# A change to a kernel

A Trainium2 kernel in raw Bass. Each change is traced through the code before it is run; then its result is given, and at the end why.

## The inputs

From the reference program:

~~~python
D_MODEL = 1024
BATCH = 1
SEQ = 1024
DEPTH = 1
CHUNK = 64
Q_BLOCK = 128
SGU_CHUNK = 128
HEAD_DIM = 64
D_ATTN = D_MODEL // 2
N_ATTN_HEADS = D_ATTN // HEAD_DIM
D_SGU = D_MODEL // 2
SGU_GROUP_DIM = 64
N_SGU_GROUPS = D_SGU // SGU_GROUP_DIM
D_MIX = D_ATTN + D_SGU
D_IN = 3 * D_ATTN + N_ATTN_HEADS + 2 * D_SGU
D_FF = -(-8 * D_MODEL // (3 * 256)) * 256
EPS = 1e-6
D_MIX_2 = D_MODEL
SC_WIDTH = D_MIX_2 // 4
SC_GROUPS = 4
SC_KERNEL = 3
GDN_WIDTH = D_MIX_2 // 2
GDN_HEADS = 4
GDN_HEAD_DIM = GDN_WIDTH // GDN_HEADS
GDN_CONV = 4
GDN_CHUNK = 64
SB_WIDTH = D_MIX_2 - SC_WIDTH - GDN_WIDTH
SB_HEADS = 4
SB_HEAD_DIM = SB_WIDTH // SB_HEADS
SB_BLOCK = 128
D_FF_2 = 256 * ((8 * D_MODEL // 3 + 255) // 256)
FFN_CONV = 3
NORM_EPS = 1e-6
SPLIT_SIZES = (SC_WIDTH, SC_WIDTH, SC_WIDTH,
               GDN_WIDTH, GDN_WIDTH, GDN_WIDTH, GDN_WIDTH, GDN_HEADS, GDN_HEADS,
               SB_WIDTH, SB_WIDTH, SB_WIDTH)
_drawn_inputs = setup_inputs
def setup_inputs(seed=0):
    out = dict(first_inputs(seed))
    for name, value in second_inputs(seed + 1).items():
        if name != "x":
            out[name + "_2"] = value
    return out
def setup_inputs(seed=0):
    import zlib
    import numpy as np
    out = dict(_drawn_inputs(seed))
    spreads = {}
    factors = {'sgu_ln_g': 3.972,
     'sgu_ln_b': 8.0,
     'w_gdn_norm_2': 8.0,
     'w_norm_ffn_2': 4.312,
     'w_norm_final_2': 2.784}
    for name, (base, spread) in spreads.items():
        noise = np.random.default_rng([zlib.crc32(name.encode()), seed]).standard_normal(out[name].shape)
        drawn = base * np.exp(spread * noise) if base else spread * noise
        out[name] = __import__('jax').numpy.asarray(drawn.astype(out[name].dtype))
    for name, factor in factors.items():
        out[name] = (out[name] * factor).astype(out[name].dtype)
    return out
~~~

## The kernel

This version passes the check below. Parts that the changes do not touch are left out, as marked.

~~~python
from contextlib import ExitStack
import concourse.bass as bass
from concourse import mybir
ALU = mybir.AluOpType
ACT = mybir.ActivationFunctionType
AX = mybir.AxisListType.X
F32 = mybir.dt.float32
F32R = mybir.dt.float32r
P = 128
S = 1024
D = 1024
NT = S // P
KD = D // P
HALF = 512
# ... lines 15 to 19 left out
RING = 4
FF = 2816
FI = FF // 256
HA = 8
# ... lines 24 to 27 left out
def setup(nc, ctx, a):
    m = Machine()
    m.nc, m.ctx, m.a = nc, ctx, a
    m.at = lambda name, shape, off, dt=F32: nc.alloc_sbuf_tensor_at(name, shape, dt, offset=BASE + int(off * KB))
    m.psum = [ctx.enter_context(nc.psum_tensor(f"bank{b}", [P, HALF], F32)) for b in range(NB)]
    m.xt_hi = m.at("xt_hi", [P, KD, S], 32, F32R)
    m.xt_lo = m.at("xt_lo", [P, KD, S], 64, F32R)
    m.w_raw = m.at("w_raw", [P, RING, HALF], 96)
    m.w_hi = m.at("w_hi", [P, RING, HALF], 104, F32R)
    m.w_lo = m.at("w_lo", [P, RING, HALF], 112, F32R)
    m.ident = m.at("ident", [P, P], 200)
# ... lines 39 to 42 left out
    m.eps = m.at("eps", [P, 1], 206.0625)
    m.loaded = [ctx.enter_context(nc.semaphore(f"slice_loaded{u}")) for u in range(RING)]
    m.hi_done = ctx.enter_context(nc.semaphore("slice_hi_done"))
    m.split = ctx.enter_context(nc.semaphore("slice_split"))
    m.used = ctx.enter_context(nc.semaphore("slice_used"))
    m.slices = 0
    m.norms = m.turns = 0
# ... lines 50 to 56 stand in the diff
    m.norm_hi = m.sem("norm_hi")
    m.norm_lo = m.sem("norm_lo")
    m.dve_step = m.sem("dve_step")
    m.act_step = m.sem("act_step")
    m.dve_steps = m.act_steps = 0
    return m
ROW = {"mix_norm_g": 0, "out_norm_g": 8, "ffn_norm_g": 16, "w_norm_mix_2": 24, "w_norm_ffn_2": 32,
       "b_s": 40, "w_sconv_2": 48, "w_gdn_conv_2": 54, "w_gdn_norm_2": 102}
# ... lines 65 to 103 stand in the diff
        if name == "dve":
            m.dve_steps += 1
            n = m.dve_steps
        else:
            m.act_steps += 1
            n = m.act_steps
        ins.then_inc(sem, 1)
        eng.wait_ge(sem, n)
    return step
def chunk_products(m, pe, base, chunk, token_major, wait_bank=None):
    for k in range(KD):
        u = k % RING
        pe.wait_ge(m.split, base + k + 1)
        for b in range(NB):
            if k == 0 and wait_bank is not None:
                wait_bank(b)
            if token_major:
                col, tok = slice(0, HALF), slice(b * P, (b + 1) * P)
                pairs = [(m.xt_hi, m.w_hi), (m.xt_hi, m.w_lo), (m.xt_lo, m.w_hi)]
                pairs = [(x[:, k, tok], w[:, u, col]) for x, w in pairs]
            else:
                h, n = b // 4, b % 4
                col, tok = slice(n * P, (n + 1) * P), slice(h * HALF, (h + 1) * HALF)
                pairs = [(m.w_hi, m.xt_hi), (m.w_hi, m.xt_lo), (m.w_lo, m.xt_hi)]
                pairs = [(w[:, u, col], x[:, k, tok]) for w, x in pairs]
            for i, (lhs, rhs) in enumerate(pairs):
                mm = pe.matmul(m.psum[b][:, :], lhs, rhs, start=k == 0 and i == 0, stop=k == KD - 1 and i == 2)
            if b == NB - 1:
                mm.then_inc(m.used, 1)
            elif k == KD - 1:
                mm.then_inc(m.bank_done, 1)
def wait_chunk_bank(m, eng, base, chunk, b):
    if b == NB - 1:
# ... lines 137 to 170 stand in the diff
                act.activation(m.xt_hi[:, k, h * HALF:(h + 1) * HALF], m.psum[i % NB][:, :], ACT.Identity,
# ... lines 172 to 180 stand in the diff
                ins.then_inc(m.norm_scaled, 1)
            for i in range(2 * KD):
                h, k = i // KD, i % KD
                dve.wait_ge(m.norm_hi, 16 * turns + i + 1)
                tok = slice(h * HALF, (h + 1) * HALF)
                dve.scalar_tensor_tensor(m.xt_lo[:, k, tok], m.psum[i % NB][:, :],
                                         m.cols[:, gcol + k:gcol + k + 1], m.xt_hi[:, k, tok].bitcast(F32),
                                         ALU.mult, ALU.subtract).then_inc(m.norm_lo, 1)
        @block.tensor
        def _(pe):
            for i in range(2 * KD):
                h, k = i // KD, i % KD
                if k == 0:
                    pe.wait_ge(m.norm_scaled, NT * turns + 4 * (h + 1))
                if i >= NB:
                    pe.wait_ge(m.norm_lo, 16 * turns + i + 1 - NB)
                for j in range(4):
                    mm = pe.transpose(m.psum[i % NB][:, j * P:(j + 1) * P],
                                      dst(4 * h + j, k * P, (k + 1) * P), m.ident[:, :])
                mm.then_inc(m.norm_turned, 1)
    m.norms += 1
    m.turns += 1
def start_stage(m, x_sb, w_s_raw, w_sT):
    nc, a = m.nc, m.a
    rows = m.at("vector_rows", [P, 3, P], 176)
    in_x, in_rows = m.sem("in_x"), m.sem("in_rows")
    made, masked, turned, cols_done = m.sem("made"), m.sem("masked"), m.sem("vec_turned"), m.sem("cols_done")
    in_ws = m.sem("in_ws")
# ... lines 209 to 214 stand in the diff
                v = a[name]
                flat = v.rearrange("a b -> (a b)") if len(v.shape) == 2 else v.rearrange("a b c -> (a b c)")
                n = flat.shape[0] // P
                sp.dma_start(rows[ROW[name]:ROW[name] + n, 0, :],
                             flat.rearrange("(r p) -> r p", p=P)).then_inc(in_rows, 16)
            f = a["w_ffn_conv_2"].rearrange("a b c -> (a b c)").rearrange("(r p) -> r p", p=P)
# ... lines 221 to 228 stand in the diff
            pool.memset(m.ident[:, :], 0.0).then_inc(made, 1)
            pool.memset(m.causal[:, :], 0.0).then_inc(made, 1)
            pool.memset(m.sel[:, :, :], 0.0).then_inc(made, 1)
            pool.memset(m.zero[:, :], 0.0).then_inc(made, 1)
            pool.memset(m.eps[:, :], EPS).then_inc(made, 1)
# ... lines 234 to 236 left out
            pool.affine_select(out=m.ident[:, :], in_=m.ident[:, :], compare_op=ALU.not_equal, fill=1.0,
# ... lines 238 to 244 left out
        def _(pe):
            pe.wait_ge(masked, 3)
            pe.wait_ge(in_rows, 16 * 11)
            for j in range(3):
                mm = pe.transpose(m.psum[0][:, j * P:(j + 1) * P], rows[:, j, :], m.ident[:, :])
            mm.then_inc(turned, 1)
            pe.wait_ge(in_ws, 16)
            for g in range(8):
                mm = pe.transpose(m.psum[1 + g // 4][:, (g % 4) * P:(g % 4 + 1) * P], w_s_raw[:, g, :], m.ident[:, :])
            mm.then_inc(turned, 1)
        @block.vector
        def _(dve):
            dve.wait_ge(turned, 1)
            dve.wait_ge(made, 7)
            dve.tensor_copy(m.cols[:, 0:ROWS1], m.psum[0][:, 0:ROWS1]).then_inc(cols_done, 1)
            dve.tensor_copy(m.cols[:, COL_FFC:COL_FFC + 88], m.psum[0][:, P:P + 88]).then_inc(cols_done, 1)
            dve.tensor_copy(m.cols[:, COL_FFC + 88:COL_FFC + 132], m.psum[0][:, 2 * P:2 * P + 44]).then_inc(cols_done, 1)
            dve.wait_ge(turned, 2)
            for c in range(2):
                dve.tensor_copy(w_sT[:, 4 * c:4 * c + 4, :],
                                m.psum[1 + c][:, :].rearrange("p (g i) -> p g i", g=4)).then_inc(cols_done, 1)
            dve.wait_ge(cols_done, 5)
            dve.memset(w_sT[64:P, :, 0:64], 0.0).then_inc(cols_done, 1)
            dve.wait_ge(cols_done, 6)
def proj1_stage(m, zu, zv, v, q, k_, sp_f, csum):
    nc, a = m.nc, m.a
    base, c0 = m.slices, m.chunks
# ... lines 272 to 277 left out
    in_small, evac, f_split, f_done = m.sem("in_small"), m.sem("p1_evac"), m.sem("f_split"), m.sem("f_done")
    sp_done, lnr, stat_done, f_evac = m.sem("softplus_done"), m.sem("ln_rstd_done"), m.sem("ln_stat"), m.sem("f_evac")
    cols = [1544, 1544 + 512, 1024, 0, 512]
    with nc.Block() as block:
        @block.sync
        def _(sp):
            sp.dma_start(wf[:, :, :], w[:, 1536:1544].rearrange("(k p) n -> p k n", p=P)).then_inc(in_small, 16)
            sp.dma_start(bf[:, :], a["b_f"].rearrange("a h -> h a")).then_inc(in_small, 16)
            sp.dma_start(lng[:, :], a["sgu_ln_g"].to_broadcast([P, 512])).then_inc(in_small, 16)
            sp.dma_start(lnb[:, :], a["sgu_ln_b"].to_broadcast([P, 512])).then_inc(in_small, 16)
            for c, col in enumerate(cols):
                load_slices(m, sp, base, 8 * c, 8, lambda j, u: (
                    m.w_raw[:, u, :], w[bass.ds((j * RING + u) * P, P), col:col + HALF]))
            sp.wait_ge(in_small, 64)
        @block.gpsimd
        def _(pool):
            pool.wait_ge(in_small, 64)
# ... lines 295 to 301 stand in the diff
            for h in range(2):
                tok = slice(h * HALF, (h + 1) * HALF)
# ... lines 304 to 308 left out
            for c in range(5):
# ... lines 310 to 314 left out
                chunk_products(m, pe, base + 8 * c, c0 + c, c < 3, wait_bank)
        @block.scalar
        def _(act):
            act.wait_ge(in_small, 64)
            for h in range(2):
                act.wait_ge(f_done, h + 1)
                act.activation(sp_f[:, 0, h * HALF:(h + 1) * HALF], m.psum[h][0:8, :], ACT.Identity,
                               bias=bf[:, 0:1]).then_inc(f_evac, 1)
# ... lines 323 to 327 left out
            for c in range(3):
                for b in range(NB):
                    wait_chunk_bank(m, act, base + 8 * c, c0 + c, b)
                    if c == 2:
                        ins = act.activation(v[:, b, :], m.psum[b][:, :], ACT.Copy)
                    else:
                        ins = act.activation((zu, zv)[c][:, b, :], m.psum[b][:, :], ACT.Gelu)
# ... lines 335 to 339 left out
        def _(dve):
# ... lines 341 to 352 left out
            for t in range(NT):
# ... lines 354 to 356 left out
                step(dve.tensor_tensor(zv[:, t, :], zv[:, t, :], lnb[:, :], ALU.add))
            for c in range(2):
                for b in range(NB):
                    wait_chunk_bank(m, dve, base + 8 * (3 + c), c0 + 3 + c, b)
                    h, n = b // 4, b % 4
                    dve.tensor_scalar((q, k_)[c][:, n, h * HALF:(h + 1) * HALF], m.psum[b][:, :],
                                      (DH ** -0.5, 1.0)[c], None, ALU.mult).then_inc(evac, 1)
    m.slices += 40
    m.chunks += 5
# ... lines 366 to 376 stand in the diff
    pta, ptd, pv, outd = m.sem("probs_t_act"), m.sem("probs_t_dve"), m.sem("pv"), m.sem("attn_out")
    cbp, cbs, mxs, nms = m.sem("c_bcast"), m.sem("c_rows_done"), m.sem("max_done"), m.sem("neg_max_done")
    def bank1(u):
        return sum(1 for x in units[:u + 1] if x[1] >= 4)
    with nc.Block() as block:
        @block.tensor
        def _(pe):
            for g in range(8):
                pe.matmul(m.psum[g][:, :], w_sT[:, g, :], zv[:, :, g * 64:(g + 1) * 64],
# ... lines 386 to 392 stand in the diff
                        pe.wait_ge(sgu_out, 8)
                    for c in range(2):
# ... lines 395 to 406 left out
            def turn(u):
                h, i = units[u]
                pe.wait_ge(expd, u + 1)
                if u:
                    pe.wait_ge(pta, u)
                    if bank1(u - 1):
# ... lines 413 to 419 stand in the diff
                pe.wait_ge(pta, u + 1)
                if i >= 4:
# ... lines 422 to 424 left out
                for j in range(i + 1):
                    mm = pe.matmul(m.psum[6][:, 64 * (u % 2):64 * (u % 2) + 64], pt[:, u % 2, j, :],
# ... lines 427 to 435 stand in the diff
            values(NU - 1)
        @block.vector
        def _(dve):
            for g in range(8):
                dve.wait_ge(sgu, g + 1)
                dve.scalar_tensor_tensor(gated[:, :, g * 64:(g + 1) * 64],
                                         m.psum[g][:, :].rearrange("p (c d) -> p c d", c=NT),
                                         m.cols[:, ROW["b_s"] + g:ROW["b_s"] + g + 1],
# ... lines 444 to 450 stand in the diff
                    dve.wait_ge(cbs, 2 * h + 2)
                    dve.tensor_tensor(cbd[:, :, :], cb[:, :].rearrange("p (t n) -> p t n", n=P),
                                      m.causal[:, :].unsqueeze(1).to_broadcast([P, NT, P]), ALU.add).then_inc(m.dve_step, 1)
                    m.dve_steps += 1
# ... lines 455 to 465 stand in the diff
                dve.wait_ge(mxs, nmx[0])
                parts = [(c, min(i * P, c + HALF)) for c in range(0, i * P, HALF)]
# ... lines 468 to 474 stand in the diff
                    dve.wait_ge(mxs, nmx[0])
                dve.tensor_scalar(nm[:, u:u + 1], mx[:, u:u + 1], -1.0, None, ALU.mult).then_inc(scored, 1)
            def second_bank(u):
                h, i = units[u]
                if i >= 4:
                    dve.wait_ge(turned, u + 1)
# ... lines 481 to 484 left out
            def out(u):
                h, i = units[u]
# ... lines 487 to 489 left out
                dve.tensor_scalar(attn[:, i, h * DH:(h + 1) * DH], m.psum[6][:, 64 * (u % 2):64 * (u % 2) + 64],
                                  rl[:, u:u + 1], None, ALU.mult).then_inc(outd, 1)
            step = in_turn(m, dve, "dve")
# ... lines 493 to 501 stand in the diff
            out(NU - 1)
        @block.scalar
        def _(act):
            def turned_probs(u):
                h, i = units[u]
                act.wait_ge(turned, u + 1)
# ... lines 508 to 510 left out
                act.activation(pt[:, u % 2, 0:n, :], m.psum[4][:, 0:n * P].rearrange("p (j n) -> p j n", n=P),
                               ACT.Copy).then_inc(pta, 1)
# ... lines 513 to 519 stand in the diff
            turned_probs(NU - 1)
def out_proj_stage(m, w, x_sb, load_x=None):
    nc = m.nc
    base, c0 = m.slices, m.chunks
    n = m.chunks
    evac = m.sem(f"out_evac{n}")
    in_x = m.sem(f"out_x{n}") if load_x is not None else None
    with nc.Block() as block:
        @block.sync
        def _(sp):
            for c in range(2):
                load_slices(m, sp, base, 8 * c, 8, lambda j, u: (
                    m.w_raw[:, u, :], w[bass.ds((j * RING + u) * P, P), c * HALF:(c + 1) * HALF]))
                if c == 0 and load_x is not None:
                    for t in range(NT):
# ... lines 535 to 541 stand in the diff
                chunk_products(m, pe, base + 8 * c, c0 + c, True,
                               (lambda b: pe.wait_ge(evac, 8 * (c - 1) + b + 1)) if c else None)
        @block.vector
        def _(dve):
            if load_x is not None:
                dve.wait_ge(in_x, 16 * NT)
            for c in range(2):
                for b in range(NB):
                    wait_chunk_bank(m, dve, base + 8 * c, c0 + c, b)
                    xs = x_sb[:, b, c * HALF:(c + 1) * HALF]
# ... lines 552 to 557 stand in the diff
    PAD = 2
    raw = m.at("hidden_raw" + tag, [P, 4, PAD + S], 152)
    hid_hi = m.at("hidden_hi" + tag, [P, 2, S], 169, F32R)
    hid_lo = m.at("hidden_lo" + tag, [P, 2, S], 177, F32R)
    mix = m.at("hidden" + tag, [P, 4, S], 0)
    up_v = w_up.rearrange("k (s n) -> k s n", s=2)
    ev_a, ev_d, dn_done, dn_ev = (m.sem(n + tag) for n in ("gate_read", "up_read", "down_done", "down_read"))
    hid, hid_a, acted, sig, tap = (m.sem(n + tag) for n in ("hidden_done", "hidden_hi_done", "hidden_prod", "silu_done", "tap_done"))
    GU, DN = 8, 4
# ... lines 567 to 574 stand in the diff
                                 up_v[k * P:(k + 1) * P, :, bass.ds(i * 256, 256)]).then_inc(m.loaded[u], 16)
            def down_slices(first, i):
                for u in range(DN):
# ... lines 578 to 591 stand in the diff
                for k in range(KD):
                    u = k % RING
                    pe.wait_ge(m.split, first + k + 1)
                    for b in range(NB):
                        if k == 0 and wait_bank is not None:
                            wait_bank(b)
                        h, j, s = b // 4, (b // 2) % 2, b % 2
                        col, tok = slice((2 * s + j) * P, (2 * s + j + 1) * P), slice(h * HALF, (h + 1) * HALF)
# ... lines 600 to 603 left out
                        if b == NB - 1:
                            mm.then_inc(m.used, 1)
                        elif k == KD - 1:
                            mm.then_inc(m.bank_done, 1)
            def down(first, i, last):
                for nh in range(2):
                    for t in range(NT):
                        if nh == 0:
                            if t == 0:
                                pe.wait_ge(m.split, first + 2)
# ... lines 614 to 645 left out
        def _(act):
# ... lines 647 to 652 left out
            def finish(i):
                if conv:
                    act.wait_ge(ev_a, 4 * i + 4)
                    act.wait_ge(ev_d, 4 * i + 4)
                    for c in range(4):
                        act.activation(mix[:, c, :], raw[:, c, PAD:PAD + S], ACT.Identity,
                                       scale=weights_of(i, c, 2)).then_inc(tap, 1)
# ... lines 660 to 734 left out
HG = 4
def proj2_stage(m, sc, qkv, gz, sqk, sv, ab):
    nc, a = m.nc, m.a
    base, c0 = m.slices, m.chunks
# ... lines 739 to 758 left out
    with nc.Block() as block:
        @block.sync
        def _(sp):
            sp.dma_start(wf[:, :, :], w[:, 2816:2824].rearrange("(k p) n -> p k n", p=P)).then_inc(in_small, 16)
            for c in range(NC):
                if len(pieces[c]) == 1:
                    col = pieces[c][0][0]
                    load_slices(m, sp, base, 8 * c, 8, lambda j, u: (
                        m.w_raw[:, u, :], w[bass.ds((j * RING + u) * P, P), col:col + HALF]))
                else:
                    for k in range(KD):
                        u = k % RING
                        sp.wait_ge(m.split, base + 8 * c + k + 1 - RING)
                        (c1, n1), (c2, n2) = pieces[c]
                        sp.dma_start(m.w_raw[:, u, 0:n1], w[k * P:(k + 1) * P, c1:c1 + n1]).then_inc(two[u], 16)
                        sp.dma_start(m.w_raw[:, u, n1:HALF], w[k * P:(k + 1) * P, c2:c2 + n2]).then_inc(m.loaded[u], 16)
            sp.wait_ge(in_small, 16)
        @block.gpsimd
        def _(pool):
            pool.wait_ge(in_small, 16)
            pool.tensor_tensor(wf_hi[:, :, :], wf[:, :, :], m.zero[:, 0:1].unsqueeze(2).to_broadcast([P, KD, 8]),
# ... lines 780 to 786 stand in the diff
                    split_slices(m, pool, base + 32 + k - RING + 1, RING)
            split_slices(m, pool, base + 40, 16)
        @block.tensor
        def _(pe):
# ... lines 791 to 798 left out
            for c in range(NC):
# ... lines 800 to 804 left out
                chunk_products(m, pe, base + 8 * c, c0 + c, c == 5, wait_bank)
        def source(job):
            kind, i = job
            return sc[:, 2 + i, :] if kind == "s" else qkv[:, i, :]
        def tap(job, n):
            kind, i = job
            col = ROW["w_sconv_2"] + 2 * (2 - n) + i if kind == "s" else ROW["w_gdn_conv_2"] + 12 * (3 - n) + i
            return m.cols[:, col:col + 1]
        @block.scalar
        def _(act):
# ... lines 815 to 822 left out
            for c in range(NC):
                for b in range(NB):
                    wait_chunk_bank(m, act, base + 8 * c, c0 + c, b)
                    h, n = b // 4, b % 4
                    if c == 5:
                        dst = gz[:, b, :]
                    else:
                        dst = place(c, n)[:, h * HALF:(h + 1) * HALF]
                    if c == 6 and b == 0:
                        act.wait_ge(sdone, 2)
                    act.activation(dst, m.psum[b][:, :], ACT.Copy,
                                   scale=SBD ** -0.5 if c == 6 and n < 2 else 1.0).then_inc(evac, 1)
# ... lines 835 to 851 left out
        def _(dve):
# ... lines 853 to 857 left out
            for x, job in enumerate(order):
                dve.wait_ge(last_tap, x + 1)
                taps = 2 if job[0] == "s" else 3
                for n in range(1, taps + 1):
                    y = conv[:, x % 2, n:S]
                    ins = dve.scalar_tensor_tensor(y, source(job)[:, 0:S - n], tap(job, n), y, ALU.mult, ALU.add)
# ... lines 864 to 872 left out
SBD = 64
# ... lines 874 to 877 left out
    at = m.at
# ... lines 879 to 891 left out
    made, rows_in, rows, turned = m.sem("delta_masks"), m.sem("delta_in"), m.sem("delta_rows"), m.sem("delta_cols")
# ... lines 893 to 916 left out
        def _(sp):
            sp.wait_ge(made, 1)
            sp.dma_start(col8[0:4, 0:1], a["gdn_dt_bias_2"].rearrange("a h -> h a")).then_inc(rows_in, 16)
            sp.dma_start(col8[0:4, 1:2], a["gdn_a_log_2"].rearrange("a h -> h a")).then_inc(rows_in, 16)
            sp.wait_ge(rows_in, 32)
# ... lines 922 to 1162 left out
    ss, rs = m.at("delta_ss", [P, NT * HG], 100), m.at("delta_rs", [P, NT * HG], 100.25)
# ... lines 1164 to 1222 left out
def stick_stage(m, sqk, sv, y):
# ... lines 1224 to 1226 left out
    zc, sp, acc, A = (m.at(n, [P, 4, HALF], 76 + 8 * i) for i, n in enumerate(("z_capped", "softplus", "later", "weights")))
    made, pe_s, dve_s, act_s, dma = m.sem("sb_made"), m.sem("sb_pe"), m.sem("sb_dve"), m.sem("sb_act"), m.sem("sb_t")
    rounds = [(g, b) for g in range(2) for b in range(4 * g + 3, -1, -1)]
    DN = 16
    evo, extra, values_in = m.sem("sb_out"), m.sem("sb_later"), m.sem("sb_values")
    def cols(g, b):
        return max(0, b - 4 * g) * P
    with nc.Block() as block:
        @block.gpsimd
        def _(pool):
            pool.memset(tri[:, :], -1.0).then_inc(made, 1)
            pool.memset(allm[:, :], -1.0).then_inc(made, 1)
            pool.memset(keep[:, :], 1.0).then_inc(made, 1)
            pool.memset(mneg[:, :], 0.0).then_inc(made, 1)
            pool.wait_ge(made, 4)
            pool.affine_select(out=tri[:, :], in_=tri[:, :], compare_op=ALU.is_ge, fill=0.0, base=0,
                               pattern=[[-1, P]], channel_multiplier=1).then_inc(made, 1)
            pool.affine_select(out=keep[:, :], in_=keep[:, :], compare_op=ALU.is_gt, fill=0.0, base=0,
                               pattern=[[1, P]], channel_multiplier=-1).then_inc(made, 1)
            pool.affine_select(out=mneg[:, :], in_=mneg[:, :], compare_op=ALU.is_gt, fill=NEG, base=0,
                               pattern=[[1, P]], channel_multiplier=-1).then_inc(made, 1)
            pool.wait_ge(made, 7)
# ... lines 1249 to 1286 left out
        def _(dve):
            for n in range(2):
                dve.wait_ge(dma, n + 1)
                for c in range(2):
                    ins = dve.tensor_copy(svt[:, 4 * c:4 * c + 4, 2 * n:2 * n + 2, :],
# ... lines 1292 to 1294 left out
            for r, (g, b) in enumerate(rounds):
                c0 = cols(g, b)
                first = b == 4 * g + 3
# ... lines 1298 to 1311 left out
                for h in range(4):
# ... lines 1313 to 1316 left out
                    elif b >= 4 * g:
# ... lines 1318 to 1320 left out
                        dve.tensor_copy(acc[:, h, c0:c0 + P], sp[:, h, c0:c0 + P]).then_inc(dve_s, 1)
                    else:
                        dve.tensor_tensor(acc[:, h, :], acc[:, h, :], sp[:, h, :], ALU.add).then_inc(dve_s, 1)
# ... lines 1324 to 1330 left out
        def _(act):
            for r, (g, b) in enumerate(rounds):
                c0 = cols(g, b)
                for h in range(4):
                    act.wait_ge(dve_s, DN * r + h + 1)
                    act.activation(zc[:, h, c0:HALF], zc[:, h, c0:HALF], ACT.Exp).then_inc(act_s, 1)
                for h in range(4):
# ... lines 1338 to 1340 left out
                    act.activation(sp[:, h, c0:HALF], zc[:, h, c0:HALF], ACT.Ln, bias=1.0).then_inc(act_s, 1)
                for h in range(4):
                    act.wait_ge(pe_s, 12 * r + 4 + h + 1)
# ... lines 1344 to 1355 stand in the diff
                h, k = i // 4, i % 4
                for j in range(4):
                    mm = pe.transpose(m.psum[i][:, j * P:(j + 1) * P], gz[:, 4 * h + j, k * P:(k + 1) * P], m.ident[:, :])
                mm.then_inc(turned, 1)
        @block.scalar
        def _(act):
            for k, src in direct:
                act.activation(m.xt_hi[:, k, :], src, ACT.Copy).then_inc(hi, 1)
            for i in range(8):
                h, k = i // 4, i % 4
                act.wait_ge(turned, i + 1)
                act.activation(m.xt_hi[:, 2 + k, h * HALF:(h + 1) * HALF], m.psum[i][:, :], ACT.Identity,
                               scale=m.cols[:, gn:gn + 1]).then_inc(hi, 1)
        @block.vector
        def _(dve):
            for n, (k, src) in enumerate(direct):
                dve.wait_ge(hi, n + 1)
                dve.tensor_tensor(m.xt_lo[:, k, :], src, m.xt_hi[:, k, :].bitcast(F32), ALU.subtract).then_inc(lo, 1)
            for i in range(8):
                h, k = i // 4, i % 4
                tok = slice(h * HALF, (h + 1) * HALF)
                dve.wait_ge(hi, 4 + i + 1)
                dve.scalar_tensor_tensor(m.xt_lo[:, 2 + k, tok], m.psum[i][:, :], m.cols[:, gn:gn + 1],
                                         m.xt_hi[:, 2 + k, tok].bitcast(F32), ALU.mult, ALU.subtract).then_inc(lo, 1)
def whole_norm_stage(m, x_sb, gain, out):
# ... lines 1381 to 1387 stand in the diff
        def _(sp):
            sp.dma_start(g[:, :], gain.rearrange("(a n) -> a n", a=1).to_broadcast([P, D])).then_inc(in_g, 16)
            for t in range(NT):
                sp.wait_ge(done, t + 1)
                sp.dma_start(out[t * P:(t + 1) * P, :], x_sb[:, t, :]).then_inc(stored, 16)
# ... lines 1393 to 1404 stand in the diff
def by_tile(ap):
    return ap.rearrange("(t p) n -> p t n", p=P)
def whole(tile):
    return lambda t, c0, c1: tile[:, t, c0:c1]
def program(m, out):
    a = m.a
    x_sb = m.at("x_sb", [P, NT, D], 120)
    spare = m.at("spare", [P, NT, D], 0)
    w_s_raw = m.at("w_s_raw", [P, 8, P], 184)
# ... lines 1414 to 1420 stand in the diff
    sp_f, csum = m.at("sp_f", [8, 3, S], 20), m.at("csum", [8, S], 4)
    proj1_stage(m, zu, zv, v, q, k_, sp_f, csum)
# ... lines 1423 to 1435 stand in the diff
    sqk, sv = m.at("sqk", [P, 4, S], 8), m.at("sv", [P, 2, S], 24)
    ab = m.at("ab", [8, S], 192)
    proj2_stage(m, sc, qkv, gz, sqk, sv, ab)
    t_at = {"a_t": m.at("a_t", [P, HG, NT, P], 32), "kd": m.at("kd", [P, HG, NT, P], 48),
            "elast": m.at("elast", [P, HG, NT], 118.75)}
    heads = [qkv[:, 4 * i:4 * i + 4, :] for i in range(3)]
    delta_stage(m, *heads, ab, t_at)
# ... lines 1443 to 1451 stand in the diff
    with ExitStack() as ctx:
        program(setup(nc, ctx, arrays), out.rearrange("a t n -> (a t) n"))
_INS = ["x", "mix_norm_g", "w_in", "b_f", "sgu_ln_g", "sgu_ln_b", "w_s", "b_s", "out_norm_g", "w_out", "ffn_norm_g",
        "w_gate_up", "w_down", "final_norm_g", "w_norm_mix_2", "w_mix_in_2", "w_sconv_2", "w_gdn_conv_2",
        "gdn_a_log_2", "gdn_dt_bias_2", "w_gdn_norm_2", "w_mix_out_2", "w_norm_ffn_2", "w_ffn_up_2",
# ... lines 1457 to 1472 left out
~~~

## The check

Each version is built for the chip and then run in the instruction-level simulator with its race detector on. The run must end, and the outputs must be finite and agree with the reference within bounds. A version can fail by a data race, a semaphore race, a deadlock, NaN or inf, wrong values, a read of memory that it has not written, or a refusal by the build. The simulator fills memory that was never written with NaN and refuses most reads of bytes that still belong to an earlier tile.

## Change 1, to the kernel above

~~~diff
--- before.py
+++ after.py
@@ -50,7 +50,8 @@
     m.sem = lambda name: ctx.enter_context(nc.semaphore(name))
     m.bank_done = m.sem("bank_done")
     m.chunks = 0
-    m.norm_square = m.sem("norm_square")
+    m.norm_square_a, m.norm_square_d = m.sem("norm_square_act"), m.sem("norm_square_dve")
+    m.squares = {"act": 0, "dve": 0}
     m.norm_rstd = m.sem("norm_rstd")
     m.norm_scaled = m.sem("norm_scaled")
     m.norm_turned = m.sem("norm_turned")
@@ -65,39 +66,36 @@
 ROWS1 = 103
 COL_FFC = ROWS1
 def load_slices(m, sp, base, first, count, source):
-    def one(j, u, fresh):
-        if not fresh:
+    with sp.Fori(1 if first == 0 else 0, count // RING) as j:
+        for u in range(RING):
             sp.wait_ge(m.split, base + first + RING * j + u + 1 - RING)
-        dst, src = source(j, u)
+            dst, src = source(j, u)
+            sp.dma_start(dst, src).then_inc(m.loaded[u], 16)
+def load_first(m, sp, base, source):
+    for u in range(RING):
+        if base:
+            sp.wait_ge(m.split, base + u + 1 - RING)
+        dst, src = source(u)
         sp.dma_start(dst, src).then_inc(m.loaded[u], 16)
-    start = 0
-    if base + first == 0:
+def split_slices(m, pool, base, count, start=0):
+    r0 = base // RING
+    with pool.Fori(start // RING, count // RING) as j:
         for u in range(RING):
-            one(0, u, True)
-        start = 1
-    with sp.Fori(start, count // RING) as j:
-        for u in range(RING):
-            one(j, u, False)
-def split_slices(m, pool, base, count):
-    r0 = base // RING
+            split_slice(m, pool, base + RING * j + u, r0 + j, u, False)
+def split_slice(m, pool, n, r, u, fresh):
     zeros = m.zero[:, 0:1].to_broadcast([P, HALF])
-    def one(j, u, fresh):
-        if not fresh:
-            pool.wait_ge(m.used, base + RING * j + u + 1 - RING)
-        pool.wait_ge(m.loaded[u], 16 * (r0 + j) + 16)
-        pool.tensor_tensor(m.w_hi[:, u, :], m.w_raw[:, u, :], zeros, ALU.add).then_inc(m.hi_done, 1)
-        pool.wait_ge(m.hi_done, base + RING * j + u + 1)
-        pool.tensor_tensor(m.w_lo[:, u, :], m.w_raw[:, u, :], m.w_hi[:, u, :].bitcast(F32),
-                           ALU.subtract).then_inc(m.split, 1)
-    start = 0
-    if base == 0:
-        for u in range(RING):
-            one(0, u, True)
-        start = 1
-    if count // RING > start:
-        with pool.Fori(start, count // RING) as j:
-            for u in range(RING):
-                one(j, u, False)
+    if not fresh:
+        pool.wait_ge(m.used, n + 1 - RING)
+    pool.wait_ge(m.loaded[u], 16 * r + 16)
+    pool.tensor_tensor(m.w_hi[:, u, :], m.w_raw[:, u, :], zeros, ALU.add).then_inc(m.hi_done, 1)
+    pool.wait_ge(m.hi_done, n + 1)
+    pool.tensor_tensor(m.w_lo[:, u, :], m.w_raw[:, u, :], m.w_hi[:, u, :].bitcast(F32),
+                       ALU.subtract).then_inc(m.split, 1)
+def split_first(m, pool, base):
+    for u in range(RING):
+        split_slice(m, pool, base + u, base // RING, u, base == 0)
+def columns_of(m, w, col):
+    return lambda u: (m.w_raw[:, u, :], w[u * P:(u + 1) * P, col:col + HALF])
 def in_turn(m, eng, name):
     sem = m.dve_step if name == "dve" else m.act_step
     def step(ins):
@@ -137,34 +135,50 @@
         eng.wait_ge(m.used, base + KD)
     else:
         eng.wait_ge(m.bank_done, (NB - 1) * chunk + b + 1)
-def norm_square_sums(m, act, src, halves, ss, junk, rstd):
-    n = halves * NT
+def square_sums(m, eng, name, src, halves, ss, junk, tiles):
     width = D // halves
-    for i in range(n):
-        t, g = i % NT, i // NT
-        if m.norms or i:
-            act.wait_ge(m.norm_square, m.norm_squares + i)
-        act.activation(junk[:, 0:width], src(t, g * width, (g + 1) * width), ACT.Square,
-                       accum_out=ss[:, i:i + 1]).then_inc(m.norm_square, 1)
-    m.norm_squares += n
-    act.wait_ge(m.norm_square, m.norm_squares)
+    for t in tiles:
+        for g in range(halves):
+            x, out, acc = src(t, g * width, (g + 1) * width), junk[:, g * width:(g + 1) * width], ss[:, g * NT + t:g * NT + t + 1]
+            sem = m.norm_square_a if name == "act" else m.norm_square_d
+            n = m.squares[name]
+            if n:
+                eng.wait_ge(sem, n)
+            if name == "act":
+                ins = eng.activation(out, x, ACT.Square, accum_out=acc)
+            else:
+                ins = eng.tensor_tensor_reduce(out, x, x, 1.0, 0.0, ALU.mult, ALU.add, acc)
+            ins.then_inc(sem, 1)
+            m.squares[name] += 1
+def inverse_rms(m, act, halves, ss, rstd, half, squares_d):
+    act.wait_ge(m.norm_square_a, m.squares["act"])
+    act.wait_ge(m.norm_square_d, squares_d)
     step = in_turn(m, act, "act")
-    step(act.activation(rstd[:, 0:n], ss[:, 0:n], ACT.Ln, scale=1.0 / width, bias=m.eps[:, 0:1]))
-    act.activation(rstd[:, 0:n], rstd[:, 0:n], ACT.Exp, scale=-0.5).then_inc(m.norm_rstd, 1)
-def norm_stage(m, src, dst, halves, gcol, scratch, extra=None):
+    pick = lambda t: t[:, 0:halves * NT].rearrange("p (g t) -> p g t", t=NT)[:, :, 4 * half:4 * half + 4]
+    step(act.activation(pick(rstd), pick(ss), ACT.Ln, scale=halves / D, bias=m.eps[:, 0:1]))
+    act.activation(pick(rstd), pick(rstd), ACT.Exp, scale=-0.5).then_inc(m.norm_rstd, 1)
+def norm_tiles(half, name):
+    return (4 * half, 4 * half + 1) if name == "act" else (4 * half + 2, 4 * half + 3)
+def norm_stage(m, src, dst, halves, gcol, scratch, first=None):
     nc = m.nc
     r, turns = m.norms, m.turns
-    ss = m.at(f"ss{r}", [P, 16], scratch + 4)
-    rstd = m.at(f"rstd{r}", [P, 16], scratch + 4.0625)
-    junk = m.at(f"junk{r}", [P, D], scratch)
-    if r == 0:
-        m.norm_squares = 0
+    ss = m.at(f"ss{r}", [P, 16], scratch + 8)
+    rstd = m.at(f"rstd{r}", [P, 16], scratch + 8.0625)
+    junk_a, junk_d = m.at(f"junk_a{r}", [P, D], scratch), m.at(f"junk_d{r}", [P, D], scratch + 4)
+    sq_d = m.squares["dve"]
     with nc.Block() as block:
-        if extra is not None:
-            extra(block)
+        if first is not None:
+            @block.sync
+            def _(sp):
+                load_first(m, sp, m.slices, first)
+            @block.gpsimd
+            def _(pool):
+                split_first(m, pool, m.slices)
         @block.scalar
         def _(act):
-            norm_square_sums(m, act, src, halves, ss, junk, rstd)
+            for half in range(2):
+                square_sums(m, act, "act", src, halves, ss, junk_a, norm_tiles(half, "act"))
+                inverse_rms(m, act, halves, ss, rstd, half, sq_d + 2 * halves * (half + 1))
             for i in range(2 * KD):
                 h, k = i // KD, i % KD
                 act.wait_ge(m.norm_turned, 16 * turns + i + 1)
@@ -172,9 +186,12 @@
                                scale=m.cols[:, gcol + k:gcol + k + 1]).then_inc(m.norm_hi, 1)
         @block.vector
         def _(dve):
-            dve.wait_ge(m.norm_rstd, r + 1)
+            for half in range(2):
+                square_sums(m, dve, "dve", src, halves, ss, junk_d, norm_tiles(half, "dve"))
             width = D // halves
             for t in range(NT):
+                if t % 4 == 0:
+                    dve.wait_ge(m.norm_rstd, 2 * r + t // 4 + 1)
                 for g in range(halves):
                     ins = dve.tensor_scalar(dst(t, g * width, (g + 1) * width), src(t, g * width, (g + 1) * width),
                                             rstd[:, g * NT + t:g * NT + t + 1], None, ALU.mult)
@@ -209,6 +226,8 @@
     with nc.Block() as block:
         @block.sync
         def _(sp):
+            for t in range(NT):
+                sp.dma_start(x_sb[:, t, :], a["x"][0, t * P:(t + 1) * P, :]).then_inc(in_x, 16)
             sp.wait_ge(made, 7)
             for name in ("mix_norm_g", "out_norm_g", "ffn_norm_g", "w_norm_mix_2", "w_norm_ffn_2", "b_s",
                          "w_sconv_2", "w_gdn_conv_2", "w_gdn_norm_2"):
@@ -221,8 +240,6 @@
             sp.dma_start(rows[0:88, 1, :], f[0:88, :]).then_inc(in_rows, 16)
             sp.dma_start(rows[0:44, 2, :], f[88:132, :]).then_inc(in_rows, 16)
             sp.dma_start(w_s_raw[:, :, :], a["w_s"].rearrange("a g i j -> i (a g) j")).then_inc(in_ws, 16)
-            for t in range(NT):
-                sp.dma_start(x_sb[:, t, :], a["x"][0, t * P:(t + 1) * P, :]).then_inc(in_x, 16)
             sp.wait_ge(in_x, 16 * NT)
         @block.gpsimd
         def _(pool):
@@ -295,7 +312,7 @@
             pool.tensor_tensor(wf_hi[:, :, :], wf[:, :, :], m.zero[:, 0:1].unsqueeze(2).to_broadcast([P, KD, 8]), ALU.add).then_inc(f_split, 1)
             pool.wait_ge(f_split, 1)
             pool.tensor_tensor(wf_lo[:, :, :], wf[:, :, :], wf_hi[:, :, :].bitcast(F32), ALU.subtract).then_inc(f_split, 1)
-            split_slices(m, pool, base, 40)
+            split_slices(m, pool, base, 40, RING)
         @block.tensor
         def _(pe):
             pe.wait_ge(f_split, 2)
@@ -366,11 +383,11 @@
 def mix1_stage(m, attn, gated, zu, zv, v, q, k_, csum, w_sT):
     nc = m.nc
     cb, cbd = m.at("c_rows", [P, S], 32), m.at("c_rows_masked", [P, NT, P], 36)
-    sc = m.at("scores", [P, 2, S], 40)
+    sc = m.at("scores", [P, 3, S], 64)
     pt = m.at("probs_t", [P, 2, NT, P], 48)
     nm, ls, rl, m0 = (m.at(n, [P, 64], 56 + i / 4) for i, n in enumerate(("neg_max", "sums", "inv_sums", "max0")))
     mx = m.at("row_max", [P, 64], 57)
-    units = [(h, i) for h in range(HA) for i in range(NT)]
+    units = [(h, i) for h in range(HA) for i in (7, 0, 6, 1, 5, 2, 4, 3)]
     NU = len(units)
     sgu, sgu_out = m.sem("sgu"), m.sem("sgu_out")
     qk, scored, expd, turned = m.sem("qk"), m.sem("scored"), m.sem("probs"), m.sem("probs_turned")
@@ -386,7 +403,7 @@
                           start=True, stop=True).then_inc(sgu, 1)
             def scores(u):
                 h, i = units[u]
-                if i == 0:
+                if u % NT == 0:
                     if u:
                         pe.wait_ge(cbs, 2 * h)
                     else:
@@ -413,7 +430,7 @@
                         pe.wait_ge(ptd, bank1(u - 1))
                 for j in range(i + 1):
                     mm = pe.transpose(m.psum[4 + j // 4][:, (j % 4) * P:(j % 4 + 1) * P],
-                                      sc[:, u % 2, j * P:(j + 1) * P], m.ident[:, :])
+                                      sc[:, u % 3, j * P:(j + 1) * P], m.ident[:, :])
                 mm.then_inc(turned, 1)
             def values(u):
                 h, i = units[u]
@@ -427,9 +444,10 @@
                                    v[:, j, h * DH:(h + 1) * DH], start=j == 0, stop=j == i)
                 mm.then_inc(pv, 1)
             scores(0)
+            scores(1)
             for u in range(NU):
-                if u + 1 < NU:
-                    scores(u + 1)
+                if u + 2 < NU:
+                    scores(u + 2)
                 turn(u)
                 if u:
                     values(u - 1)
@@ -444,7 +462,7 @@
                                          zu[:, :, g * 64:(g + 1) * 64], ALU.add, ALU.mult).then_inc(sgu_out, 1)
             def score(u):
                 h, i = units[u]
-                if i == 0:
+                if u % NT == 0:
                     for c in range(2):
                         dve.wait_ge(cbp, 2 * h + c + 1)
                         dve.tensor_copy(cb[:, c * HALF:(c + 1) * HALF], m.psum[7][:, :]).then_inc(cbs, 1)
@@ -455,11 +473,11 @@
                     dve.wait_ge(m.dve_step, m.dve_steps)
                 s = u % 2
                 dve.wait_ge(qk, u + 1)
-                if u >= 2:
-                    dve.wait_ge(turned, u - 1)
+                if u >= 3:
+                    dve.wait_ge(turned, u - 2)
                 c0, d0 = i // 4, (i % 4) * P
                 first = m0 if i else mx
-                ins = dve.tensor_tensor_reduce(sc[:, s, i * P:(i + 1) * P], m.psum[2 * s + c0][:, d0:d0 + P],
+                ins = dve.tensor_tensor_reduce(sc[:, u % 3, i * P:(i + 1) * P], m.psum[2 * s + c0][:, d0:d0 + P],
                                                cbd[:, i, :], 1.0, NEG * 10, ALU.add, ALU.max, first[:, u:u + 1])
                 ins.then_inc(mxs, 1)
                 nmx[0] += 1
@@ -468,7 +486,7 @@
                 for n, (c, e) in enumerate(parts):
                     src = m0 if n == 0 else mx2
                     dst = mx if n == len(parts) - 1 else mx2
-                    ins = dve.tensor_tensor_reduce(sc[:, s, c:e], m.psum[2 * s + c // HALF][:, 0:e - c],
+                    ins = dve.tensor_tensor_reduce(sc[:, u % 3, c:e], m.psum[2 * s + c // HALF][:, 0:e - c],
                                                    cb[:, c:e], 1.0, src[:, u:u + 1], ALU.add, ALU.max, dst[:, u:u + 1])
                     ins.then_inc(mxs, 1)
                     nmx[0] += 1
@@ -493,9 +511,10 @@
             nmx = [0]
             mx2 = m.at("max1", [P, 64], 57.25)
             score(0)
+            score(1)
             for u in range(NU):
-                if u + 1 < NU:
-                    score(u + 1)
+                if u + 2 < NU:
+                    score(u + 2)
                 second_bank(u)
                 if u:
                     out(u - 1)
@@ -513,7 +532,7 @@
             for u in range(NU):
                 h, i = units[u]
                 act.wait_ge(scored, u + 1)
-                act.activation(sc[:, u % 2, 0:(i + 1) * P], sc[:, u % 2, 0:(i + 1) * P], ACT.Exp,
+                act.activation(sc[:, u % 3, 0:(i + 1) * P], sc[:, u % 3, 0:(i + 1) * P], ACT.Exp,
                                bias=nm[:, u:u + 1], accum_out=ls[:, u:u + 1]).then_inc(expd, 1)
                 if u:
                     turned_probs(u - 1)
@@ -535,7 +554,7 @@
                         sp.dma_start(x_sb[:, t, :], load_x[t * P:(t + 1) * P, :]).then_inc(in_x, 16)
         @block.gpsimd
         def _(pool):
-            split_slices(m, pool, base, 16)
+            split_slices(m, pool, base, 16, RING)
         @block.tensor
         def _(pe):
             for c in range(2):
@@ -552,6 +571,9 @@
                     dve.tensor_tensor(xs, m.psum[b][:, :], xs, ALU.add).then_inc(evac, 1)
     m.slices += 16
     m.chunks += 2
+def up_first(m, w_up):
+    v = w_up.rearrange("k (s n) -> k s n", s=2)
+    return lambda u: (m.w_raw[:, u, :].rearrange("p (s n) -> p s n", s=2), v[u * P:(u + 1) * P, :, 0:256])
 def ffn_stage(m, w_up, w_down, x_sb, conv):
     nc = m.nc
     base, c0, tag = m.slices, m.chunks, "_conv" if conv else ""
@@ -567,8 +589,8 @@
     with nc.Block() as block:
         @block.sync
         def _(sp):
-            def up_slices(first, i):
-                for k in range(GU):
+            def up_slices(first, i, start=0):
+                for k in range(start, GU):
                     u, n = k % RING, first + k
                     sp.wait_ge(m.split, n + 1 - RING)
                     sp.dma_start(m.w_raw[:, u, :].rearrange("p (s n) -> p s n", s=2),
@@ -578,14 +600,14 @@
                     sp.wait_ge(m.split, first + u + 1 - RING)
                     sp.dma_start(m.w_raw[:, u, :], w_down[bass.ds(i * 256 + (u % 2) * P, P),
                                                           (u // 2) * HALF:(u // 2 + 1) * HALF]).then_inc(m.loaded[u], 16)
-            up_slices(base, 0)
+            up_slices(base, 0, RING)
             with sp.Fori(0, FI - 1) as i:
                 up_slices(base + GU + 12 * i, i + 1)
                 down_slices(base + 2 * GU + 12 * i, i)
             down_slices(base + GU + 12 * (FI - 1), FI - 1)
         @block.gpsimd
         def _(pool):
-            split_slices(m, pool, base, 12 * FI)
+            split_slices(m, pool, base, 12 * FI, RING)
         @block.tensor
         def _(pe):
             def up(first, wait_bank):
@@ -780,7 +802,7 @@
                                ALU.add).then_inc(f_split, 1)
             pool.wait_ge(f_split, 1)
             pool.tensor_tensor(wf_lo[:, :, :], wf[:, :, :], wf_hi[:, :, :].bitcast(F32), ALU.subtract).then_inc(f_split, 1)
-            split_slices(m, pool, base, 32)
+            split_slices(m, pool, base, 32, RING)
             for k in range(KD):
                 pool.wait_ge(two[k % RING], 16 * (k // RING + 1))
                 if k % RING == RING - 1:
@@ -1344,12 +1366,18 @@
                     if r:
                         act.wait_ge(pe_s, 12 * (r - 1) + 8 + h + 1)
                     act.activation(A[:, h, c0:HALF], m.psum[h][:, c0:HALF], ACT.Exp).then_inc(act_s, 1)
-def gather_stage(m, sc, gz, y_sb):
+def gather_stage(m, sc, gz, y_sb, first):
     nc = m.nc
     hi, lo, turned = m.sem("gather_hi"), m.sem("gather_lo"), m.sem("gather_turned")
     gn = ROW["w_gdn_norm_2"]
     direct = [(0, sc[:, 0, :]), (1, sc[:, 1, :]), (6, y_sb[:, 0, :]), (7, y_sb[:, 1, :])]
     with nc.Block() as block:
+        @block.sync
+        def _(sp):
+            load_first(m, sp, m.slices, first)
+        @block.gpsimd
+        def _(pool):
+            split_first(m, pool, m.slices)
         @block.tensor
         def _(pe):
             for i in range(8):
@@ -1381,7 +1409,9 @@
     nc = m.nc
     r = m.norms
     ss, rstd = m.at(f"ss_whole{r}", [P, 16], 60), m.at(f"rstd_whole{r}", [P, 16], 60.125)
-    junk, g = m.at(f"junk_whole{r}", [P, D], 52), m.at(f"gain_whole{r}", [P, D], 56)
+    junk_a, junk_d = m.at(f"junk_whole_a{r}", [P, D], 48), m.at(f"junk_whole_d{r}", [P, D], 52)
+    g = m.at(f"gain_whole{r}", [P, D], 56)
+    sq_d = m.squares["dve"]
     in_g, done, stored = (m.sem(f"{n}{r}") for n in ("in_gain", "normed", "stored"))
     with nc.Block() as block:
         @block.sync
@@ -1393,12 +1423,17 @@
             sp.wait_ge(stored, 16 * NT)
         @block.scalar
         def _(act):
-            norm_square_sums(m, act, whole(x_sb), 1, ss, junk, rstd)
+            for half in range(2):
+                square_sums(m, act, "act", whole(x_sb), 1, ss, junk_a, norm_tiles(half, "act"))
+                inverse_rms(m, act, 1, ss, rstd, half, sq_d + 2 * (half + 1))
         @block.vector
         def _(dve):
-            dve.wait_ge(m.norm_rstd, r + 1)
+            for half in range(2):
+                square_sums(m, dve, "dve", whole(x_sb), 1, ss, junk_d, norm_tiles(half, "dve"))
             dve.wait_ge(in_g, 16)
             for t in range(NT):
+                if t % 4 == 0:
+                    dve.wait_ge(m.norm_rstd, 2 * r + t // 4 + 1)
                 dve.scalar_tensor_tensor(x_sb[:, t, :], x_sb[:, t, :], rstd[:, t:t + 1], g[:, :],
                                          ALU.mult, ALU.mult).then_inc(done, 1)
     m.norms += 1
@@ -1414,7 +1449,8 @@
     w_sT = m.at("w_sT", [P, 8, P], 16)
     start_stage(m, x_sb, w_s_raw, w_sT)
     spare1 = m.at("x_scaled", [P, NT, D], 152)
-    norm_stage(m, whole(x_sb), whole(spare1), 1, ROW["mix_norm_g"], 8)
+    norm_stage(m, whole(x_sb), whole(spare1), 1, ROW["mix_norm_g"], 8,
+               columns_of(m, a["w_in"][0], 1544))
     zu, zv = m.at("zu", [P, NT, 512], 120), m.at("zv", [P, NT, 512], 136)
     v = m.at("v", [P, NT, 512], 152)
     q, k_ = m.at("q", [P, 4, S], 168), m.at("k", [P, 4, S], 184)
@@ -1423,13 +1459,14 @@
     mix1_stage(m, zv, zu, zu, zv, v, q, k_, csum, w_sT)
     def merged(t, c0, c1):
         return zv[:, t, c0:c1] if c1 <= 512 else zu[:, t, c0 - 512:c1 - 512]
-    norm_stage(m, merged, merged, 2, ROW["out_norm_g"], 8)
+    norm_stage(m, merged, merged, 2, ROW["out_norm_g"], 8, columns_of(m, a["w_out"][0], 0))
     out_proj_stage(m, a["w_out"][0], x_sb, a["x"][0])
-    norm_stage(m, whole(x_sb), whole(spare), 1, ROW["ffn_norm_g"], 152)
+    norm_stage(m, whole(x_sb), whole(spare), 1, ROW["ffn_norm_g"], 152, up_first(m, a["w_gate_up"][0]))
     ffn_stage(m, a["w_gate_up"][0], a["w_down"][0], x_sb, False)
     x_dram = m.nc.dram_tensor("x_between", [S, D], F32, kind="Internal").ap()
     whole_norm_stage(m, x_sb, a["final_norm_g"], x_dram)
-    norm_stage(m, whole(x_sb), whole(spare), 1, ROW["w_norm_mix_2"], 152)
+    norm_stage(m, whole(x_sb), whole(spare), 1, ROW["w_norm_mix_2"], 152,
+               columns_of(m, a["w_mix_in_2"][0], 0))
     sc = m.at("sc", [P, 6, S], 0)
     qkv = m.at("qkv", [P, 12, S], 120)
     gz = m.at("gz", [P, NT, 512], 168)
@@ -1443,9 +1480,9 @@
     scan_stage(m, *heads, t_at, gz)
     y_sb = m.at("y_sb", [P, 2, S], 184)
     stick_stage(m, sqk, sv, y_sb)
-    gather_stage(m, sc, gz, y_sb)
+    gather_stage(m, sc, gz, y_sb, columns_of(m, a["w_mix_out_2"][0], 0))
     out_proj_stage(m, a["w_mix_out_2"][0], x_sb, x_dram)
-    norm_stage(m, whole(x_sb), whole(spare), 1, ROW["w_norm_ffn_2"], 152)
+    norm_stage(m, whole(x_sb), whole(spare), 1, ROW["w_norm_ffn_2"], 152, up_first(m, a["w_ffn_up_2"][0]))
     ffn_stage(m, a["w_ffn_up_2"][0], a["w_ffn_down_2"][0], x_sb, True)
     whole_norm_stage(m, x_sb, a["w_norm_final_2"], out)
 def build(nc, out, **arrays):
~~~

### Trace

1. The hunks in order.
- Setup: `norm_square` becomes two semaphores plus the counter `m.squares`.
- Ring helpers: `load_slices` starts at trip 1 when `first == 0`; `load_first`, `split_first` and `columns_of` are new; `split_slices` takes `start`.
- Norm: squares are shared by ScalarE and VectorE; `norm_rstd` rises twice per norm. `junk_a` is at scratch, `junk_d` at scratch+4, `ss` at scratch+8, `rstd` at scratch+8.0625.
- Start stage: x loads are issued first.
- Proj1, out_proj, ffn, proj2: the first four slices are skipped, having been prefetched.
- Mix1: `scores` has three slots at 64 KB, units come in a new order, lookahead is two.
- Gather: prefetch added. Whole norm: two junk buffers at 48 and 52.
- Program: passes the prefetch sources.

2. Ring counts. Is any slice loaded or split twice, or never? With base 0, `load_first` loads slices 0..3 with no wait; `load_slices` with first 0 and count 8 runs j = 1 only, waiting for `split >= RING*1 + u + 1 - RING` = u+1, which `split_first` supplies. `split_slices(m, pool, base, 40, RING)` runs j = 1..9, n = 4..39, r = 1..9, waiting for `loaded[u] >= 16*r+16`, so 32 at r = 1: two loads. Chunk 1 (first 8) runs j = 0,1. For base 40, `load_first` waits for split 37..40, already reached, and `split_first` waits for `used >= 37..40`, reached after proj1. The ffn's `up_slices(base, 0, RING)` covers k = 4..7. Counts agree. For proj2, chunk 0 must start at column 0; the `pieces` definition is left out.

3. Sources. `columns_of(..., 1544)` matches `cols[0] = 1544` of proj1; `up_first` matches `up_v` at i = 0; out_proj chunk 0 starts at column 0. The ring at 96..120 KB lies apart from x_sb (120..152), xt (32..96) and norm scratch. In gather the stick buffers, 76..108, are dead and the operands `sc`, `gz`, `y_sb` lie elsewhere.

4. Norm waits. DVE makes `2*halves` squares per half, and ACT waits for `sq_d + 2*halves*(half+1)`. For halves 1 that is 2 and 4 in the first norm. ACT handles tiles 0,1 then 4,5; DVE 2,3 then 6,7. The scale pass at t = 0 waits for `2*r+1`, at t = 4 for `2*r+2`. Each norm raises `norm_rstd` twice, whole norms included. For the in-place `merged` norm, could DVE scale tiles 4,5 while ACT still squares them? The t = 4 wait follows ACT's second half, whose inverse waits for `norm_square_a`. That wait closes it.

5. Norm addresses. The first norm has scratch 8: `junk_a` 8..12, `junk_d` 12..16, `ss` 16..16.0625, `rstd` 16.0625..16.125 KB. Who else lives at 16? `w_sT = m.at("w_sT", [P, 8, P], 16)` is 8·128·4 = 4096 bytes per partition, 16..20 KB. `start_stage` fills it before this norm, and mix1 reads it with `pe.matmul(m.psum[g][:, :], w_sT[:, g, :], ...)` after it. Formerly `ss` sat at 12, `rstd` at 12.0625, clear of it.

6. Does anything rewrite `w_sT` between? `norm_stage` and `proj1_stage` do not receive it; the program's order is start, norm, proj1, mix1. So at mix1 the bytes hold: `w_sT[:, 0, 0:8]` the eight sums of squares (halves is 1, so columns t = 0..7), and `w_sT[:, 0, 16:24]` the eight inverse rms values. `ss[8:16]` and `rstd[8:16]` are not written, so columns 8..15 and 24..31 keep their weights.

7. Effect. In group 0, output positions i = 0..7 and 16..23 of every 128-token block use wrong mixing weights, over all 128 source positions, including those the memset `w_sT[64:P, :, 0:64]` zeroed. A sum of 1024 squares is far from a mixing weight, so rows i = 0..7 of the 64 channels of `gated` are dominated by it. The out norm rescales but keeps the direction wrong, and out_proj carries it into x. All values stay finite: the sums are finite positive numbers and the bytes are written, so no NaN arises.

8. Could this show as a race first? The `ss` writes come in a later block than the DVE writes of `w_sT` (`dve.wait_ge(cols_done, 6)` drains them), and the PE read is two stages later. The ordering is the ordinary stage ordering, so the overwrite is ordered.

9. Mix1 slots. `score(u)` for u = 3 writes slot 0, waiting for `turned >= 1`: unit 0 has been transposed. General: `turned >= u-2` covers unit u-3, the slot's previous owner. Does it deadlock? At loop u, PE does `scores(u+2)`, then `turn(u)`; DVE's `score(u+2)` needs `turned >= u`, from `turn(u-1)`, earlier on PE. `turn(u)` needs `ptd` for u-1, made by `second_bank(u-1)` before `score(u+2)`. The cycle does not form. The wait guarding the score banks is among the left-out lines.

10. Mix1 order and space. A new head is now keyed on `u % NT == 0`, right because the first i of each head is 7. For i = 0, `first` is mx and parts is empty. Scores at 64..76 KB replace xt_lo, dead until the next norm. `bank1` counts units by i, so it follows the new order.

11. Remaining. Whole norm: 48..60.2 KB lies in xt_hi, dead by then. Norm scratch 152 reaches 160.125, beyond x_sb's end at 152. The second scratch-8 norm also covers 16 KB, but `w_sT` is dead by then.

12. Forecast: the one certain fault is the overwrite in step 5. It occurs on every schedule, raises no wait conflict and leaves finite numbers, so the expected failure is wrong output values.

Verdict before the run: it gives wrong values (chance of passing: 4 in 100).

### Result

The version read memory that it had not written, or went out of bounds.

~~~text
RuntimeError: Attempt to read data for sbuf tensor w_sT_63 (id: 20) accessed memory that's potentially conflicting with
  - ss0_155 (line 31, 
~~~

## Trying a fix

Step 5 found this overlap: the cut message names `w_sT_63` as the tensor read and `ss0_155`, allocated through the `m.at` lambda, as its conflict. A repair must move the first norm's scratch clear of 16..20 KB; starting at 4 does so.

~~~diff
--- before.py
+++ after.py
@@ -1450,5 +1450,5 @@
     start_stage(m, x_sb, w_s_raw, w_sT)
     spare1 = m.at("x_scaled", [P, NT, D], 152)
-    norm_stage(m, whole(x_sb), whole(spare1), 1, ROW["mix_norm_g"], 8,
+    norm_stage(m, whole(x_sb), whole(spare1), 1, ROW["mix_norm_g"], 4,
                columns_of(m, a["w_in"][0], 1544))
     zu, zv = m.at("zu", [P, NT, 512], 120), m.at("zv", [P, NT, 512], 136)
~~~

The first norm's scratch becomes 4..12.125 KB, so `ss0` and `rstd0` end below `w_sT`. `csum` at 4..8 KB is written only in the later proj1 stage, and the full size is still below 16. No count changes. The remaining risk is a fault hidden until now, likely in the left-out bank waits of mix1 with lookahead two, or in a later norm's prefetch. Chance of passing: 82 in 100.

The patched version passed the check.

The pass bears out the overlap of step 5 as the only fault that stopped this check; it does not show the patched version correct on a chip, where it was not run. The patch cures it by placement: no added wait, and no part of the change given up. The try's word that a repair "must move the first norm's scratch" is too strict: moving `w_sT`, or only `ss0` and `rstd0`, to free bytes would part them as well. The forecast's word on `csum` rests partly on left-out lines of proj1, though its `m.at` call is printed after the first norm's. The out norm may keep 8, since mix1's last read of `w_sT` precedes it.

## Why change 1 failed

The rule that decides the case is that one tensor's bytes must not be reused before its last read unless that tensor is written again before it is read; it comes from the code and the message. Before the change the same scratch argument gave a norm that ended at 12.125 KB, so the offsets alone protected the weights, with no wait or name behind them. By the code a chip would be harmed too, computing with sums and inverse rms values as mixing weights.

The trace in hindsight. Steps 5 and 6 found the cause, with the right addresses and order. The error is in step 12, which ranks the outcome: "raises no wait conflict and leaves finite numbers, so the expected failure is wrong output values." It assumed that the read in mix1 would go through and return the overwritten words. The simulator instead stopped that read as "potentially conflicting" with a later tensor's bytes, before any output existed. `alloc_sbuf_tensor_at` gives each tensor its own name and address, so the two claims on the bytes were there to be checked. Step 7's finite-value argument is sound arithmetic on the bytes but answers what a chip would compute.

Step 8's reason that the overwrite is ordered explains only why no race is reported first. No second fault was named, and the patched version showed none.

To carry over. When scratch at hand-given offsets grows, check the new start and end of each piece against every tensor still to be read. In this simulator most such overlaps fail as a refused read of conflicting bytes, before wrong values can be compared.
